# A change to a kernel

A Trainium2 kernel in Tile. Each change is traced through the code before it is run; then its result is given, and at the end why.

## The inputs

From the reference program:

~~~python
D_MODEL = 1024
BATCH = 1
SEQ = 1024
DEPTH = 1
ML_HEADS = 4
ML_DIM = 64
ML_WIDTH = ML_HEADS * ML_DIM
ML_CHUNK = 64
CONV_W = 4
DA_HEADS = 4
DA_QK_DIM = 32
DA_V_DIM = 2 * DA_QK_DIM
DA_WIDTH = DA_HEADS * DA_V_DIM
NSA_HEADS = 8
NSA_GROUPS = 2
NSA_REP = NSA_HEADS // NSA_GROUPS
NSA_DIM = 64
NSA_WIDTH = NSA_HEADS * NSA_DIM
NSA_KV = NSA_GROUPS * NSA_DIM
CMP_BLOCK = 32
CMP_STRIDE = 16
CMP_HIDDEN = 4 * NSA_DIM
SEL_BLOCK = 64
SEL_TOPK = 16
WINDOW = 512
Q_BLOCK = 128
D_MIX = ML_WIDTH + DA_WIDTH + NSA_WIDTH
D_FF = 4 * D_MODEL
EPS = 1e-6
FORCE_SCORE = 1e4
IN_SIZES = (ML_WIDTH, ML_WIDTH, ML_WIDTH, ML_WIDTH, ML_HEADS, ML_HEADS,
            2 * DA_HEADS * DA_QK_DIM, 2 * DA_HEADS * DA_QK_DIM, DA_WIDTH,
            NSA_WIDTH, NSA_KV, NSA_KV, NSA_KV, NSA_KV, NSA_KV, NSA_KV, 3 * NSA_HEADS)
IN_COLS = sum(IN_SIZES)
kernel_name = 'hybrid_mlstm_diffattn_nsa_block'
F32 = jnp.float32
_drawn_inputs = setup_inputs
def setup_inputs(seed: int = 0) -> dict:
    key = jax.random.key(seed)
    ks = jax.random.split(key, 18)
    def nrm(k, shape, scale):
        return jax.random.normal(k, shape, F32) * scale
    x = nrm(ks[0], (BATCH, SEQ, D_MODEL), 1.0)
    norm1 = 1.0 + nrm(ks[1], (DEPTH, D_MODEL), 0.02)
    w_in = nrm(ks[2], (DEPTH, D_MODEL, IN_COLS), D_MODEL ** -0.5)
    ml_conv = nrm(ks[3], (DEPTH, CONV_W, 2 * ML_WIDTH), CONV_W ** -0.5)
    ig_bias = nrm(ks[4], (DEPTH, ML_HEADS), 0.1)
    fg_bias = jnp.linspace(3.0, 6.0, ML_HEADS, dtype=F32)[None, :] + nrm(ks[5], (DEPTH, ML_HEADS), 0.01)
    ml_gate_bias = jnp.concatenate([ig_bias, fg_bias], axis=-1)
    ml_norm = 1.0 + nrm(ks[6], (DEPTH, ML_WIDTH), 0.02)
    da_lambda = nrm(ks[7], (DEPTH, 4, DA_QK_DIM), 0.1)
    da_norm = 1.0 + nrm(ks[8], (DEPTH, DA_WIDTH), 0.02)
    nsa_pe = nrm(ks[9], (DEPTH, 2, CMP_BLOCK, NSA_DIM), 0.1)
    nsa_w1 = nrm(ks[10], (DEPTH, 2, CMP_BLOCK * NSA_DIM, CMP_HIDDEN), (CMP_BLOCK * NSA_DIM) ** -0.5)
    nsa_w2 = nrm(ks[11], (DEPTH, 2, CMP_HIDDEN, NSA_DIM), CMP_HIDDEN ** -0.5)
    w_out = nrm(ks[12], (DEPTH, D_MIX, D_MODEL), D_MIX ** -0.5)
    norm2 = 1.0 + nrm(ks[13], (DEPTH, D_MODEL), 0.02)
    w_ff1 = nrm(ks[14], (DEPTH, D_MODEL, D_FF), D_MODEL ** -0.5)
    w_ff2 = nrm(ks[15], (DEPTH, D_FF, D_MODEL), D_FF ** -0.5)
    final_norm = 1.0 + nrm(ks[16], (D_MODEL,), 0.02)
    return {'x': x, 'norm1': norm1, 'w_in': w_in, 'ml_conv': ml_conv, 'ml_gate_bias': ml_gate_bias,
            'ml_norm': ml_norm, 'da_lambda': da_lambda, 'da_norm': da_norm, 'nsa_pe': nsa_pe,
            'nsa_w1': nsa_w1, 'nsa_w2': nsa_w2, 'w_out': w_out, 'norm2': norm2,
            'w_ff1': w_ff1, 'w_ff2': w_ff2, 'final_norm': final_norm}
def setup_inputs(seed=0):
    import zlib
    import numpy as np
    out = dict(_drawn_inputs(seed))
    spreads = {}
    factors = {'ml_norm': 83.631,
     'da_norm': 110.864,
     'nsa_pe': 38.638,
     'norm2': 12.252,
     'final_norm': 23.56,
     'nsa_w1': 3.465,
     'nsa_w2': 2.956}
    for name, (base, spread) in spreads.items():
        noise = np.random.default_rng([zlib.crc32(name.encode()), seed]).standard_normal(out[name].shape)
        drawn = base * np.exp(spread * noise) if base else spread * noise
        out[name] = jnp.asarray(drawn.astype(out[name].dtype))
    for name, factor in factors.items():
        out[name] = (out[name] * factor).astype(out[name].dtype)
    return out
~~~

## The kernel

This version passes the check below. Parts that the changes do not touch are left out, as marked.

~~~python
import math
from contextlib import ExitStack
import concourse.bass as bass
import concourse.tile as tile
from concourse import mybir
from concourse._compat import with_exitstack
F32 = mybir.dt.float32
F32R = mybir.dt.float32r
BF16 = mybir.dt.bfloat16
AF = mybir.ActivationFunctionType
ALU = mybir.AluOpType
AX = mybir.AxisListType
PSUM = bass.MemoryType.PSUM
P = 128
S = 1024
D = 1024
NT = S // P
KT = D // P
DFF = 4096
EPS = 1e-6
NEG = -1e30
LAM_INIT = 0.8 - 0.6 * math.exp(-0.3 * 0)
C_MLQ, C_MLK, C_MLV, C_MLO, C_MLI = 0, 256, 512, 768, 1024
C_DAQ, C_DAK, C_DAV = 1032, 1288, 1544
C_NSQ, C_KC, C_VC, C_KS, C_VS, C_KW, C_VW, C_NSG = 1800, 2312, 2440, 2568, 2696, 2824, 2952, 3080
def f32(ap):
    return ap.bitcast(F32)
# ... lines 28 to 48 left out
):
# ... lines 50 to 56 left out
    def rows_bc(src, n, off=0):
        return bass.AP(tensor=src.tensor, offset=src.offset + off, ap=[[0, P], [1, n]])
    const = ctx.enter_context(tc.tile_pool(name="const", bufs=1))
    sm = ctx.enter_context(tc.tile_pool(name="sm", bufs=3))
    up = ctx.enter_context(tc.tile_pool(name="up", bufs=32))
    mm = ctx.enter_context(tc.tile_pool(name="mm", bufs=6, space=PSUM))
    dr = ctx.enter_context(tc.tile_pool(name="dr", bufs=1, space=bass.MemoryType.DRAM))
    mix_d = dr.tile([2, S, 512], F32, name="mix_d")
    da_d = dr.tile([2, 2, 2, P, S], F32, name="da_d")
    nq_d = dr.tile([2, 4, P, S], F32, name="nq_d")
    act_d = dr.tile([4, DFF // (2 * P), P, 2, 512], F32, name="act_d")
    x2_d = dr.tile([S, D], F32, name="x2_d")
    UW = 1056
    def unit(name, shape=(P, 1024), dt=F32):
        v = up.tile([P, UW], dt, tag="u", name=name)[:, 0:math.prod(shape[1:])]
        return v.rearrange("p (a b) -> p a b", a=shape[1]) if len(shape) == 3 else v
    groups = {}
    turns = {}
    def bank(name, shape=(P, 512), tag="d"):
        ids = groups[tag]
        turns[tag] = turns.get(tag, -1) + 1
        i = ids[turns[tag] % len(ids)]
        return mm.tile(list(shape), F32, tag=f"p{i}", name=name, bufs=1)
    def set_banks(**g):
        groups.clear()
        groups.update(g)
# ... lines 83 to 96 left out
    def merged(*streams):
        res = []
        def rec(c, fn):
            return c, (lambda: res.append((c, fn)))
        merge(*[([rec(c, fn) for c, fn in st], w) for st, w in streams])
        return res
    def small(name, n, dt=F32, p=P, bufs=None):
        return sm.tile([p, n], dt, tag=name, name=name, bufs=bufs)
    def hi_lo(src, hi, lo, scale=1.0, eng=nc.vector):
        nc.scalar.activation(hi, src, AF.Copy, scale=scale)
        if scale == 1.0:
            eng.tensor_tensor(lo, src, f32(hi), op=ALU.subtract)
        else:
            nc.vector.scalar_tensor_tensor(lo, src, scale, f32(hi), op0=ALU.mult, op1=ALU.subtract)
    ident = const.tile([P, P], F32, name="ident")
# ... lines 112 to 114 left out
    identb = const.tile([P, P], BF16, name="identb")
    nc.vector.tensor_copy(identb, ident)
    mhalf = const.tile([P, 32], F32, name="mhalf")
    nc.vector.memset(mhalf, -0.5)
    sg0 = const.tile([P, 1], F32, name="sg0")
    tc.keep_in_program_order(nc.scalar.activation(sg0, mhalf[:, 0:1], AF.Sigmoid))
    def rstd_of(name, ss, n, width):
        v = small(name + "_v", n)
        nc.vector.tensor_scalar(v, ss, 1.0 / width, EPS, op0=ALU.mult, op1=ALU.add)
        r = small(name + "_r", n)
        nc.gpsimd.tensor_tensor(r, v, mhalf[:, :n], op=ALU.pow)
        return r
    def norm_pre(name, xt, g_bc, t):
        junk = unit(f"{name}_j{t}")
        ss = small("n_ss", 1)
        nc.scalar.activation(junk, xt, AF.Square, accum_out=ss)
        r = rstd_of("n", ss, 1, D)
        nc.vector.scalar_tensor_tensor(junk, xt, r[:, 0:1], g_bc, op0=ALU.mult, op1=ALU.mult)
        return junk
    def norm_post(name, xs, dst_hi, dst_lo, t):
        h, tt = t // 4, t % 4
        for z in range(2):
            pt = bank(f"{name}_pt{t}_{z}", (P, 4, P))
            for k in range(4):
                kt = 4 * z + k
                nc.tensor.transpose(pt[:, k, :], xs[:, kt * P:(kt + 1) * P], ident)
            his, los = ([d[h][2 * z + u][:, :, tt * P:(tt + 1) * P] for u in range(2)] for d in (dst_hi, dst_lo))
            for u in range(2):
                nc.scalar.copy(his[u], pt[:, 2 * u:2 * u + 2, :])
            for u in range(2):
                nc.vector.tensor_tensor(los[u], pt[:, 2 * u:2 * u + 2, :], f32(his[u]), op=ALU.subtract)
    def T_tiles(name):
        return [[unit(f"{name}{h}_{q}", (P, 2, 512), F32R) for q in range(4)] for h in range(2)]
# ... lines 148 to 150 left out
    xts = []
    def pin_load(dst, src):
        tc.keep_in_program_order(nc.sync.dma_start(dst, src))
    def load_x(t):
        xt = unit(f"x{t}")
        pin_load(xt, x[t * P:(t + 1) * P, :])
        xts.append(xt)
    load_x(0)
    pin_load(g1, rows_bc(norm1, D))
    def T_mov(tiles, kt, h):
        return tiles[h][kt // 2][:, kt % 2, :]
    def T_stat(tiles, kt, t):
        tt = t % 4
        return tiles[t // 4][kt // 2][:, kt % 2, tt * P:(tt + 1) * P]
    NA = 264
    o_sb = [unit(f"o{i}", (P, 4, 256)) for i in range(2)]
    dav, vsw = [], []
    gif = const.tile([P, NT, 8], F32, name="gif")
    gns = const.tile([P, NT, 24], F32, name="gns")
    wstk = ExitStack()
    wT = wstk.enter_context(tc.tile_pool(name="wT", bufs=2))
    mlstk = ExitStack()
    mlp = mlstk.enter_context(tc.tile_pool(name="mlp", bufs=2, side="right"))
    vaug = mlp.tile([P, NT, 4, 65], F32, name="vaug", bufs=1)
    nc.gpsimd.memset(vaug[:, :, :, 64:65], 1.0)
    gb = const.tile([P, 8], F32, name="gb")
    wg = mlp.tile([P, KT, 24], F32, name="wg", bufs=1)
# ... lines 178 to 180 left out
        def load():
            st["raw"] = [unit(f"{name}_raw{q}", (P, 4, NA)) for q in range(2)]
            for q in range(2):
                o = 0
                for c0, c in cols:
                    pin_load(st["raw"][q][:, :, o:o + c], w_in_r[:, 4 * q:4 * q + 4, c0:c0 + c])
                    o += c
        def split():
            st["w"] = [], []
            for q in range(2):
                wh = unit(f"{name}_hi{q}", (P, 4, NA), F32R)
                wl = unit(f"{name}_lo{q}", (P, 4, NA), F32R)
                hi_lo(st["raw"][q][:, :, 0:n], wh[:, :, 0:n], wl[:, :, 0:n], eng=nc.gpsimd if name == "pA" and q == 0 else nc.vector)
                if g0 is not None:
                    hi_lo(wg[:, 4 * q:4 * q + 4, g0:g0 + 8], wh[:, :, n:n + 8], wl[:, :, n:n + 8])
                st["w"][0].append(wh)
                st["w"][1].append(wl)
        def tok(t):
            wh, wl = st["w"]
            pt = bank(f"{name}_p{t}")
            i = 0
            for a, b in ((hTh, wh), (hTl, wh), (hTh, wl)):
                for kt in range(KT):
                    nc.tensor.matmul(pt[:, :NA], T_stat(a, kt, t), b[kt // 4][:, kt % 4, :], start=(i == 0), stop=(i == 23))
                    i += 1
            evac(t, pt)
        return [(0.1, load), (0.1, split)] + [(2.7, lambda t=t: tok(t)) for t in range(NT)]
    def evA(t, pt):
        nc.scalar.activation(o_sb[t // 4][:, t % 4, :], pt[:, 0:256], AF.Sigmoid)
        nc.vector.tensor_tensor(gif[:, t, :], pt[:, 256:264], gb, op=ALU.add)
    def evB(t, pt):
        nc.scalar.copy(vaug[:, t, :, 0:64], pt[:, :256].rearrange("p (h d) -> p h d", h=4))
        nc.vector.tensor_copy(gns[:, t, 0:8], pt[:, 256:264])
    def evC(t, pt):
        if t % 4 == 0:
            dav.append(unit(f"dav{t // 4}", (P, 4, 256)))
        nc.scalar.copy(dav[t // 4][:, t % 4, :], pt[:, :256])
        nc.vector.tensor_copy(gns[:, t, 8:16], pt[:, 256:264])
    def evD(t, pt):
        if t % 4 == 0:
            vsw.append(unit(f"vsw{t // 4}", (P, 4, 256)))
        nc.scalar.copy(vsw[t // 4][:, t % 4, 0:128], pt[:, 0:128])
        nc.vector.tensor_copy(vsw[t // 4][:, t % 4, 128:256], pt[:, 128:256])
        nc.vector.tensor_copy(gns[:, t, 16:24], pt[:, 256:264])
        if t == NT - 1:
            nc.scalar.activation(gns, gns, AF.Sigmoid)
# ... lines 227 to 235 left out
    def warm(n):
        for _ in range(n):
            tc.keep_in_program_order(nc.tensor.matmul(warm_ps, identb, identb[:, None, :].to_broadcast([P, 4, P]),
                                                      start=True, stop=True))
# ... lines 240 to 256 left out
    def proj_T(name, c0, evac):
        st = {}
        def load():
            st["raw"] = wT.tile([P, KT, P], F32, tag="raw", name=f"{name}_raw", bufs=2)
            (pin_load if name[:3] == "pml" else nc.sync.dma_start)(st["raw"], w_in_r[:, :, c0:c0 + P])
        def split():
            wh = wT.tile([P, KT, P], F32R, tag="hi", name=f"{name}_hi", bufs=2)
            wl = wT.tile([P, KT, P], F32R, tag="lo", name=f"{name}_lo", bufs=2)
            hi_lo(st["raw"], wh, wl)
            st["w"] = wh, wl
        def half(h):
            wh, wl = st["w"]
            pt = bank(f"{name}_p{h}")
            i = 0
            for kt in range(KT):
                for a, b in ((wh, hTh), (wl, hTh), (wh, hTl)):
                    nc.tensor.matmul(pt, a[:, kt, :], T_mov(b, kt, h), start=(i == 0), stop=(i == 23))
                    i += 1
            evac(h, pt)
        return [(0.1, load), (0.1, split), (5.2, lambda: half(0)), (5.2, lambda: half(1))]
    def run(tasks):
        for _, fn in tasks:
            fn()
# ... lines 280 to 296 left out
    cw = const.tile([P, 4, 4], F32, name="cw")
# ... lines 298 to 318 left out
    gml = mlp.tile([P, 256], F32, name="gml", bufs=1)
    nc.sync.dma_start(gml, rows_bc(ml_norm, 256))
    def head_norm(name, sq, y, dst, gain, n):
        nc.vector.tensor_tensor(sq, y, y, op=ALU.mult)
        ss = small(name + "_hs", n)
        nc.vector.tensor_reduce(ss, sq.rearrange("p (h d) -> p h d", h=n), axis=AX.X, op=ALU.add)
        r = rstd_of(name, ss, n, 64)
        y3 = y.rearrange("p (h d) -> p h d", h=n)
        (nc.gpsimd if name == "da" else nc.vector).tensor_tensor(y3, y3, r[:, :, None].to_broadcast([P, n, 64]), op=ALU.mult)
        nc.gpsimd.tensor_tensor(dst, y, gain, op=ALU.mult)
    tri = mlp.tile([P, P], F32, name="tri", bufs=1)
# ... lines 330 to 332 left out
    NR = NT * 4
    selr = mlp.tile([NR, NT], F32R, name="selr", bufs=1)
    sel = mlp.tile([NR, NT], F32, name="sel", bufs=1)
    nc.vector.tensor_reduce(sel, ident[0:NR, 0:NR].rearrange("p (c h) -> p c h", h=4), axis=AX.X, op=ALU.add)
    nc.vector.tensor_copy(selr, sel)
    hm = mlp.tile([NR, 4], F32, name="hm", bufs=1)
    nc.vector.tensor_reduce(hm, ident[0:NR, 0:NR].rearrange("p (c h) -> p h c", h=4), axis=AX.X, op=ALU.add)
    par = mlp.tile([NR, 2, 64], F32, name="par", bufs=1)
    nc.vector.tensor_reduce(par[:, :, 0:1], ident[0:NR, 0:NR].rearrange("p (n a) -> p a n", a=2), axis=AX.X, op=ALU.add)
    nc.vector.tensor_copy(par[:, :, 1:64], par[:, :, 0:1].to_broadcast([NR, 2, 63]))
    msk = mlp.tile([NR, 2 * NT], F32, name="msk", bufs=1)
    nc.vector.tensor_reduce(msk, ident[0:NR, 0:NR].rearrange("p (n a) -> p n a", a=2), axis=AX.X, op=ALU.add)
    def mrow(name, n=P, p=NR, dt=F32):
        return mlp.tile([p, n], dt, name=name, bufs=1)
    ipre = gif[:, :, 0:4]
    fpre = gif[:, :, 4:8]
    logf = mlp.tile([P, NT, 4], F32, name="logf", bufs=1)
    bu = mlp.tile([P, 2, NT, 4], F32, name="bu", bufs=1)
# ... lines 351 to 363 left out
    cmD = mlp.tile([NR, 2, 2, P], F32R, name="cmD", bufs=1)
    Cst = [mlp.tile([P, 2, 130], F32, name=f"Cst{i}", bufs=1) for i in range(2)]
# ... lines 366 to 368 left out
    cols = mlp.tile([P, 3, NT, 4], F32, name="cols", bufs=1)
    slast = mlp.tile([P, NT, 2], F32, name="slast", bufs=1)
    l_a = mlp.tile([P, NT, 4], F32, name="l_a", bufs=1)
    def pre_gates():
        nc.vector.tensor_scalar(l_a, fpre, -1.0, None, op0=ALU.mult)
        nc.vector.tensor_tensor(l_a, l_a, fpre, op=ALU.min)
        nc.scalar.activation(l_a, l_a, AF.Exp)
        nc.scalar.activation(l_a, l_a, AF.Ln, bias=1.0)
        nc.vector.tensor_scalar(logf, fpre, 0.0, None, op0=ALU.min)
        nc.vector.tensor_tensor(logf, logf, l_a, op=ALU.subtract)
    def pre_cumsum():
        pb_ = bank("mlb", tag="pre")
        nc.tensor.matmul(pb_[:, 0:NR], tri, logf.rearrange("p c h -> p (c h)"), start=True, stop=True)
        nc.vector.tensor_copy(bu[:, 0].rearrange("p c h -> p (c h)"), pb_[:, 0:NR])
        nc.vector.tensor_tensor(bu[:, 1], ipre, bu[:, 0], op=ALU.subtract)
    def pre_rows():
        pr = bank("mlr", tag="pre")
        nc.tensor.transpose(pr[0:NR, 0:P], bu[:, 0].rearrange("p c h -> p (c h)"), ident)
        nc.tensor.transpose(pr[0:NR, P:2 * P], bu[:, 1].rearrange("p c h -> p (c h)"), ident)
        nc.vector.tensor_copy(bT, pr[0:NR, 0:P])
        nc.vector.tensor_copy(uT, pr[0:NR, P:2 * P])
        nc.vector.tensor_tensor_scan(cmx, zrow, uT, -3.0e38, ALU.add, ALU.max)
        nc.vector.tensor_copy(gl[:, 0:1], bT[:, P - 1:P])
        nc.vector.tensor_copy(gl[:, 1:2], cmx[:, P - 1:P])
    def pre_stab():
        p1 = bank("mlp1", tag="pre")
        nc.tensor.transpose(p1[0:1, 0:NR], gl[:, 0:1], ident[0:NR, 0:NR])
        nc.tensor.transpose(p1[0:1, NR:2 * NR], gl[:, 1:2], ident[0:NR, 0:NR])
        nc.vector.tensor_copy(g1r, p1[0:1, 0:2 * NR])
        for c in range(NT - 1):
            a, b = slice(4 * c, 4 * c + 4), slice(4 * c + 4, 4 * c + 8)
            nc.vector.tensor_tensor(mrd[:, b], mp[:, a], g1r[:, NR + 4 * c:NR + 4 * c + 4], op=ALU.max)
            nc.vector.tensor_tensor(mp[:, b], f32(mrd[:, b]), g1r[:, a], op=ALU.add)
    def pre_weights():
        p2 = bank("mlp2", tag="pre")
        nc.tensor.transpose(p2[0:NR, 0:1], mp, ident[0:1, 0:1])
        nc.vector.tensor_copy(mcol[:, 0:1], p2[0:NR, 0:1])
        nc.vector.tensor_scalar(cm, cmx, mcol[:, 0:1], None, op0=ALU.max)
        nc.vector.tensor_scalar(mcol[:, 1:2], cmf[:, P - 1:P], -1.0, None, op0=ALU.mult)
        for h in range(4):
            nc.vector.tensor_scalar(cmD[:, h % 2, h // 2, :], cmf, hm[:, h:h + 1], None, op0=ALU.mult)
        nc.scalar.activation(er, cmf, AF.Exp, bias=mcol[:, 0:1], scale=-1.0)
        nc.scalar.activation(uT, uT, AF.Exp, bias=mcol[:, 1:2])
        nc.vector.tensor_tensor(bT, bT, cmf, op=ALU.add)
        nc.scalar.activation(bT, bT, AF.Exp, scale=-1.0)
    def pre_cols():
        pcol = bank("mlcol", tag="pre")
        for i, rows in enumerate((er, uT, bT)):
            nc.tensor.transpose(pcol[:, i * NR:(i + 1) * NR], rows, ident[0:NR, 0:NR])
        nc.vector.tensor_copy(cols.rearrange("p a c h -> p (a c h)"), pcol[:, 0:3 * NR])
        nc.vector.tensor_scalar(cols[:, 1], cols[:, 1], 0.125, None, op0=ALU.mult)
        nc.vector.tensor_scalar(msk, msk, er[:, P - 1:P], None, op0=ALU.mult)
        nc.tensor.matmul(pcol[:, 128:128 + 2 * NT], par.rearrange("p a m -> p (a m)"), msk, start=True, stop=True)
        nc.vector.tensor_copy(slast.rearrange("p c j -> p (c j)"), pcol[:, 128:128 + 2 * NT])
# ... lines 423 to 428 left out
    def ml_a(c):
# ... lines 430 to 436 left out
        Et = mlp.tile([P, 2, 2, P], F32, tag="E", name=f"E{c}", bufs=2)
# ... lines 438 to 442 left out
        Wt = mlp.tile([P, 2, 2, P], F32, tag="W", name=f"W{c}", bufs=2)
# ... lines 444 to 446 left out
        if c < NT - 1:
# ... lines 448 to 450 left out
            kw_ = mlp.tile([P, 4, 64], F32, tag="kw", name=f"kw{c}", bufs=2)
# ... lines 452 to 454 left out
    def ml_b(c):
# ... lines 456 to 479 left out
        num = mlp.tile([P, 4, 65], F32, tag="num", name=f"num{c}", bufs=2)
# ... lines 481 to 492 left out
        y = mlp.tile([P, 256], F32, tag="y", name=f"mly{c}", bufs=2)
# ... lines 494 to 497 left out
        head_norm("ml", mlp.tile([P, 256], F32, tag="sq", name=f"mlsq{c}", bufs=1), y, yv, gml, 4)
        nc.sync.dma_start(mix_d[0, c * P:(c + 1) * P, 0:256], yv)
    ml_tasks = [(2.0, lambda: ml_a(0))]
    for c in range(NT):
        if c + 1 < NT:
            ml_tasks.append((2.0, lambda c=c: ml_a(c + 1)))
        ml_tasks.append((2.2, lambda c=c: ml_b(c)))
    def proj_staged(nm, c0, dst, scale):
        d = {}
        def ev(h, pt):
            if h == 0:
                d["h"], d["l"] = unit(nm + "_sh", dt=F32R), unit(nm + "_sl", dt=F32R)
            hs = slice(512 * h, 512 * h + 512)
            hi_lo(pt, d["h"][:, hs], d["l"][:, hs], scale)
            if h == 1:
                nc.sync.dma_start(dst(0), f32(d["h"]))
                nc.sync.dma_start(dst(1), f32(d["l"]))
        return proj_T(nm, c0, ev)
    KH, KL = {}, {}
# ... lines 517 to 534 left out
        def ev(h, pt):
            if h == 0:
                raws[nm] = [unit(f"{nm}T{g}") for g in range(2)]
            for g in range(2):
                dst = raws[nm][g]
                r = slice(64 * g, 64 * g + 64)
                eng = nc.scalar.copy if g == 0 else nc.vector.tensor_copy
                eng(dst[0:64, 512 * h:512 * h + 512], pt[r, :])
                if h == 0:
                    eng(dst[64:128, 0:511], pt[r, 1:512])
                else:
                    eng(dst[64:128, 511:1023], pt[r, :])
        return proj_T(nm, c0, ev)
    NCB = 63
    w2c = mlp.tile([P, 2, 2, 64], F32, name="w2c", bufs=1)
    pe2 = const.tile([P, 2, 16], F32, name="pe2")
    kcs_h = const.tile([P, 2, 64], F32R, name="kcs_h")
    kcs_l = const.tile([P, 2, 64], F32R, name="kcs_l")
    vcs = const.tile([P, 2, 2, 64], F32, name="vcs")
    def cmp_setup():
        nc.sync.dma_start(w2c, nsa_w2[0].rearrange("v (k p) d -> p v k d", p=P))
        pe_raw = unit("pe_raw")[0:32, 0:P]
        nc.sync.dma_start(pe_raw, nsa_pe[0].rearrange("v (a b) d -> (v a) (b d)", b=2))
        pe_ps = bank("pe_ps", tag="pre")
        nc.tensor.transpose(pe_ps[:, 0:32], pe_raw, ident[0:32, 0:32])
        nc.vector.tensor_copy(pe2.rearrange("p a b -> p (a b)"), pe_ps[:, 0:32])
        nc.gpsimd.memset(vcs, 0.0)
    def compress(v, nm):
        st = {}
        w1v = nsa_w1[0, v].rearrange("(a p) f -> p a f", p=P)
        def part(a4):
# ... lines 566 to 575 left out
            for aa in range(4):
                a = 4 * a4 + aa
                blk = mlp.tile([P, 2 * NCB], F32, tag="blk", name=f"blk{nm}{a}", bufs=3)
# ... lines 579 to 641 left out
    mdiag = const.tile([P, P], BF16, name="mdiag")
# ... lines 643 to 645 left out
    mtail = const.tile([P, P], BF16, name="mtail")
# ... lines 647 to 649 left out
    mcmp = const.tile([P, NT, 64], BF16, name="mcmp")
# ... lines 651 to 653 left out
    ones32 = const.tile([P, 32], F32, name="ones32")
    nc.vector.memset(ones32, 1.0)
    dstk = ExitStack()
    wkd = dstk.enter_context(tc.tile_pool(name="wkd", bufs=2, side="right"))
    gda = wkd.tile([P, 256], F32, name="gda", bufs=1)
    nc.sync.dma_start(gda, rows_bc(da_norm, 256))
    nc.vector.tensor_scalar(gda, gda, 1.0 - LAM_INIT, None, op0=ALU.mult)
    def dtile(name, shape, tag, dt=F32):
        return wkd.tile(shape, dt, tag=tag, name=name, bufs={"big": 5, "hd": 3, "dq": 2}[tag])
    nlam = const.tile([P, 1], F32, name="nlam")
    def da_lam():
        lam_in = dtile("lam_in", [P, P], "hd")
        nc.sync.dma_start(lam_in, rows_bc(da_lambda, P))
        lam_p = dtile("lam_p", [P, P], "hd")
        l4 = lam_in.rearrange("p (a d) -> p a d", a=4)
        lp = lam_p[:, 0:64].rearrange("p (a d) -> p a d", a=2)
        nc.vector.tensor_tensor(lp, l4[:, 0:4:2, :], l4[:, 1:4:2, :], op=ALU.mult)
        lam_s = small("lam_s", 2, bufs=1)
        nc.vector.tensor_reduce(lam_s, lp, axis=AX.X, op=ALU.add)
        nc.scalar.activation(lam_s, lam_s, AF.Exp)
        nc.vector.tensor_tensor(nlam, lam_s[:, 1:2], lam_s[:, 0:1], op=ALU.subtract)
        nc.vector.tensor_scalar(nlam, nlam, -LAM_INIT, None, op0=ALU.add)
    dk = {}
    def da_keys(j):
        for jj in range(4):
            K = unit(f"dK{j}{jj}", dt=F32R)
            for b in range(2):
                src = da_d[1, j, b, 32 * jj:32 * jj + 32, :]
                nc.sync.dma_start(f32(K[64 * b:64 * b + 64]), bass.AP(tensor=src.tensor, offset=src.offset,
                                                                     ap=[[0, 2], [S, 32], [1, S]]))
            dk[4 * j + jj] = K
    def da_query(j, qt, st):
        Q = dtile(f"dQ{j}_{qt}", [P, 4, P], "dq", F32R)
        for i in range(4):
            src = da_d[0, j, i % 2, :, qt * P:(qt + 1) * P]
            nc.sync.dma_start(f32(Q[32 * i:32 * i + 32]), bass.AP(tensor=src.tensor, offset=src.offset,
                                                                 ap=[[S, 32], [32 * S, 4], [1, P]]))
        st["Q"] = Q
    def da_score(j, qt, hh, st):
# ... lines 693 to 698 left out
        for m in range(2):
            mp_ = 4 * j + 2 * hh + m
            Q, K = st["Q"][:, 2 * hh + m, :], dk[mp_]
# ... lines 702 to 746 left out
    def da_fin(j, qt, st):
        po = st["po"]
        oT = dtile(f"daoT{j}_{qt}", [P, P], "hd")
        nc.scalar.copy(oT, po[:, 0:P])
        nc.tensor.transpose(po[:, P:2 * P], oT, ident)
        y = dtile(f"day{j}_{qt}", [P, 3, P], "hd")
        nc.vector.tensor_tensor(y[:, 0].rearrange("p (h d) -> p h d", h=2), po[:, P:2 * P].rearrange("p (h d) -> p h d", h=2),
                                st["rden"][:, :, None].to_broadcast([P, 2, 64]), op=ALU.mult)
        head_norm("da", y[:, 1], y[:, 0], y[:, 2], gda[:, P * j:P * (j + 1)], 2)
        nc.sync.dma_start(mix_d[0, qt * P:(qt + 1) * P, 256 + P * j:256 + P * (j + 1)], y[:, 2])
# ... lines 757 to 769 left out
    x2 = {}
    wo = {}
    def wo_load(kt):
        raw = unit(f"wor{kt}")
        nc.sync.dma_start(raw, w_out_r[:, kt, :])
        hi, lo = unit(f"woh{kt}", dt=F32R), unit(f"wol{kt}", dt=F32R)
        hi_lo(raw, hi, lo, eng=nc.gpsimd if kt < 4 else nc.vector)
        wo[kt] = hi, lo
# ... lines 778 to 801 left out
    def wo_tasks(part, ts):
        return [(4.0, lambda t=t: wo_part(part, t)) for t in ts]
    def wo_loads(part):
        return [(0.5, lambda k=k: wo_load(4 * part + k)) for k in range(4)]
# ... lines 806 to 808 left out
    d0 = da_tasks(0)
    da = d0[:-8] + [(0.1, lambda: da_keys(1))] + d0[-8:] + da_tasks(1)
    CUT = 10
    merge((tq, 1.0), (da[:-CUT], 1.0))
    wstk.close()
    nstk = ExitStack()
    wkn = nstk.enter_context(tc.tile_pool(name="wkn", bufs=2))
    def ntile(name, shape, tag):
        return wkn.tile(shape, F32, tag=tag, name=name, bufs={"pt": 3, "acc": 4, "hc": 3, "ot": 2, "y": 3}[tag])
    CC = 2.0
    CB, CN = "w", 1
    ns_st = [dict() for _ in range(NT)]
    def ns_q(qt):
        st = ns_st[qt]
        st["y"] = ntile(f"yns{qt}", [P, 512], "y")
        QS = unit(f"QS{qt}", (P, 8, P), F32R)
        M2 = unit(f"M2{qt}", (P, 8, P), F32R)
        for dst, z in ((QS[0:64], 0), (QS[64:128], 1), (M2[0:64], 0)):
            src = nq_d[z, 0, :, qt * P:(qt + 1) * P]
            nc.sync.dma_start(f32(dst), bass.AP(tensor=src.tensor, offset=src.offset,
                                                ap=[[S, 64], [64 * S, 8], [1, P]]))
        st["QS"], st["M2"] = QS, M2
# ... lines 831 to 833 left out
    def ns_cmp_score(qt, i):
        st = ns_st[qt]
        if i == 0:
            st["c"] = bank(f"nsc{qt}", tag="ch")
            nc.tensor.matmul(st["c"].rearrange("p (h c) -> p h c", h=8), identb,
                             mcmp[:, qt, None, :].to_broadcast([P, 8, 64]), start=True, stop=False)
        h, z = i // 2, i % 2
        nc.tensor.matmul(st["c"][:, h * 64:(h + 1) * 64], st["QS"][:, h, :], (kcs_h, kcs_l)[z][:, h // 4, :],
                         start=False, stop=(i == 15))
    def ns_cmp(qt):
        st = ns_st[qt]
        gt = gns[:, qt, :].rearrange("p (h b) -> p h b", b=3)
        sps = st["c"]
        nmc = small("nmc", 8)
        nc.vector.tensor_reduce(nmc, sps.rearrange("p (h c) -> p h c", h=8), axis=AX.X, op=ALU.max, negate=True)
        nc.vector.tensor_scalar(nmc, nmc, 1e29, None, op0=ALU.min)
        pc = ntile(f"pc{qt}", [P, 8, 64], "hc")
# ... lines 851 to 863 left out
        py = bank(f"nscy{qt}", tag="ch")
        for j in range(4):
            nc.tensor.matmul(py[:, j * P:(j + 1) * P], pcT[:, j, :], vcs[:, j // 2].rearrange("p a d -> p (a d)"),
                             start=True, stop=True)
        nc.scalar.copy(st["y"], py)
    def ns_range(br, qt):
        k0 = 0 if br == "s" else max(0, qt - 4)
        return k0, qt + 1 - k0
    def ns_max(qt):
        st = ns_st[qt]
        tasks = []
        cs = [(0.1, lambda i=i: ns_cmp_score(qt, i)) for i in range(16)]
        for bi, br in enumerate(("s", "w")):
            k0, nk = ns_range(br, qt)
            kl = nk * P
            for pi, off in enumerate(range(0, kl, 512)):
                w = min(512, kl - off)
                nb = 512 // w
                def piece(h0, bi=bi, br=br, pi=pi, off=off, w=w, nb=nb, k0=k0, kl=kl):
# ... lines 883 to 886 left out
                    mk = []
                    if br == "w" and qt >= 4 and off == 0:
                        mk.append((0, mtail))
                    if off + w == kl:
                        mk.append((w - P, mdiag))
                    for i, h in enumerate(hs):
                        nc.tensor.matmul(m3[:, i, :], st["QS"][:, h, :], KH[br, h // 4][:, k0 * P + off:k0 * P + off + w],
                                         start=(i == 0), stop=(i == n - 1 and not mk))
                        if br == CB:
                            for _ in range(CN if w >= 256 else 0):
                                if cs:
                                    cs.pop(0)[1]()
                    for z, (c0, m) in enumerate(mk):
                        nc.tensor.matmul(m3[:, :, c0:c0 + P], identb, m[:, None, :].to_broadcast([P, n, P]),
                                         start=False, stop=(z == len(mk) - 1))
                    dst = (st["nm"] if pi == 0 else st["nm2"])[:, 8 * bi + h0:8 * bi + h0 + n]
                    nc.vector.tensor_reduce(dst, m3, axis=AX.X,
                                            op=ALU.max, negate=True)
                    if pi == 1 and h0 + n >= 8:
                        a = st["nm"][:, 8 * bi:8 * bi + 8]
                        nc.vector.tensor_tensor(a, a, st["nm2"][:, 8 * bi:8 * bi + 8], op=ALU.min)
                for h0 in range(0, 8, nb):
                    tasks.append((0.42 * w * min(nb, 8) / 1000.0 + 0.05, lambda h0=h0, f=piece: f(h0)))
        def rows():
            pt = bank(f"nsr{qt}", tag="rw")
            nc.tensor.transpose(pt[0:16, 0:P], st["nm"], ident)
            mr = small("ns_mr", P, F32R, 16, bufs=1)
            nc.vector.tensor_copy(mr, pt[0:16, 0:P])
            for bi in range(2):
                nc.sync.dma_start(f32(st["M2"][64 + bi:65 + bi, :, :]), f32(mr[8 * bi:8 * bi + 8, :]))
        tasks.append((0.15, rows))
        return [(0.05, lambda: ns_q(qt))] + tasks + [(CC + 0.05, lambda: (run(cs), ns_cmp(qt)))]
    def ns_attn(qt):
        st = ns_st[qt]
        units = [(bi, br, k) for bi, br in enumerate(("s", "w")) for k in range(ns_range(br, qt)[1])]
        tasks = []
        def score(bi, br, k):
# ... lines 924 to 926 left out
            for g in range(2):
                gs = slice(4 * g, 4 * g + 4)
                s_ = bank(f"nst{br}{qt}_{k}_{g}", tag="st")
                nc.tensor.matmul(s_, KL[br, g][0:66, ks], st["M2"][0:66, gs, :], start=True, stop=False)
                nc.tensor.matmul(s_, KH[br, g][:, ks], st["QS"][:, gs, :], start=False, stop=True)
                nc.scalar.activation(pT[:, g, :], s_, AF.Exp)
            pv = pT.rearrange("p g (r q) -> p (g r) q", r=4)
            if k == nk - 1:
                nc.gpsimd.affine_select(out=pv, in_=pv, compare_op=ALU.is_ge, fill=0.0, base=0,
                                        pattern=[[0, 8], [1, P]], channel_multiplier=-1)
            if br == "w" and qt >= 4 and k == 0:
                nc.gpsimd.affine_select(out=pv, in_=pv, compare_op=ALU.is_gt, fill=0.0, base=0,
                                        pattern=[[0, 8], [-1, P]], channel_multiplier=1)
# ... lines 940 to 965 left out
        for i, u in enumerate(units):
            tasks.append((0.9, lambda u=u: score(*u)))
            if i > 0:
                tasks.append((1.1, lambda u=units[i - 1]: pv_(*u)))
        tasks.append((0.9, lambda u=units[-1]: pv_(*u)))
        return tasks
    def ns_fin(qt):
# ... lines 973 to 975 left out
        for i, (br, g) in enumerate((b, g) for b in ("s", "w") for g in range(2)):
            nc.tensor.matmul(pd[32 * i:32 * i + 32, :], ones32, st["acc", br][g], start=True, stop=True)
        dsb = ntile(f"dsb{qt}", [P, 4, P], "hc")
        nc.scalar.copy(dsb.rearrange("p r q -> p (r q)"), pd)
# ... lines 980 to 996 left out
    ORDER = list(range(NT))[::-1]
# ... lines 998 to 1003 left out
    FIN = 2
    FC = 256
    ff_first = []
    def ff_early(i):
        raw, hi, lo = (dtile(f"f1{z}0_{i}", [P, 4, FC], "big", F32 if z == "r" else F32R) for z in "rhl")
        nc.sync.dma_start(raw, w1_r[:, 4 * i:4 * i + 4, 0:FC])
        hi_lo(raw, hi, lo)
        ff_first.append((hi, lo))
    FE = 6
    t0, t1 = [t for t in range(NT) if t not in T0], list(ORDER)
    for i, qt in enumerate(ORDER):
        cur = ns_attn(qt)
        if i > 0:
            cur.insert(min(FIN, len(cur)), (3.0, lambda q=ORDER[i - 1]: ns_fin(q)))
        if i + 1 < NT:
            cur = merged((cur, 1.0), (ns_max(ORDER[i + 1]), 1.0))
        fill = []
        fill += wo_tasks(0, [t0.pop(0) for _ in range(F0[i]) if t0])
        if not t0 and F0[i]:
            fill += wo_loads(1)
        fill += wo_tasks(1, [t1.pop(0) for _ in range(F1[i])])
        if i == FE:
            fill += [(0.5, lambda z=z: ff_early(z)) for z in range(2)]
        merge((cur, 1.0), ([(6.0, lambda: None)] + fill, 1.0))
    ns_fin(ORDER[-1])
    run(wo_tasks(1, t1))
# ... lines 1030 to 1034 left out
    for t in ORDER:
        xs = norm_pre("n2", x2[t], g2, t)
        nc.gpsimd.dma_start(x2_d[t * P:(t + 1) * P, :], x2[t])
        if h2h[t // 4][0] is None:
            for q in range(4):
                h2h[t // 4][q] = unit(f"h2h{t // 4}_{q}", (P, 2, 512), F32R)
# ... lines 1041 to 1044 left out
    ffp = ctx.enter_context(tc.tile_pool(name="ffp", bufs=1))
    ffq = None
    NF = DFF // FC
    rings = {"w": [5, 4, 0], "t": [2, 0, 0], "s": [4, 0, 0], "f": [0, 7, 0]}
    def ring(kind, name, shape, dt=F32):
        r = rings[kind]
        i = r[2] % (r[0] if ffq is None else r[0] + r[1])
        r[2] += 1
        return (ffp if i < r[0] else ffq).tile(list(shape), dt, tag=f"{kind}{i}", name=name, bufs=1)
    def ff_load(c):
        raws = []
        for i in range(2):
            r = unit(f"f1r{c}_{i}", (P, 4, FC))
            nc.sync.dma_start(r, w1_r[:, 4 * i:4 * i + 4, c * FC:(c + 1) * FC])
            raws.append(r)
        return raws
    def act_out(c, z, a):
        nc.gpsimd.dma_start(act_d[z // 2, c, :, z % 2], a)
    def act_blocks(c, a):
        (a11, a21), (a12, a22) = a
        ss = ring("t", f"as{c}", (P, 2, 512))
        nc.vector.tensor_tensor(ss[:, 0], a21, a22, op=ALU.add)
        nc.vector.tensor_tensor(a21, a11, a21, op=ALU.subtract)
        nc.vector.tensor_tensor(ss[:, 1], ss[:, 0], a11, op=ALU.subtract)
        s4 = ring("s" if ffq is None else "f", f"a4{c}", (P, 512))
        nc.vector.tensor_tensor(s4, a12, ss[:, 1], op=ALU.subtract)
        nc.gpsimd.dma_start(act_d[0, c], ss)
        act_out(c, 3, a21)
        act_out(c, 6, s4)
    ACT_AT = ((5, None), (4, 2))
    def ff1_plain(c, w):
        acts = [[None, None], [None, None]]
        for m in range(2):
            for h in (1, 0):
                pt = bank(f"ff1_{c}_{m}_{h}")
                i = 0
                for kt in range(KT):
                    wh, wl = (w[kt // 4][z][:, kt % 4, m * P:(m + 1) * P] for z in range(2))
                    for a, b in ((wh, h2h), (wl, h2h), (wh, h2l)):
                        nc.tensor.matmul(pt, a, T_mov(b, kt, h), start=(i == 0), stop=(i == 23))
                        i += 1
                r_ = ring("s" if ffq is None else "f", f"fr{c}{m}{h}", (P, 512))
                nc.scalar.activation(r_, pt, AF.Relu)
                nc.scalar.activation(r_, r_, AF.Square)
                acts[m][1 - h] = r_
                if ACT_AT[m][1 - h] is not None:
                    act_out(c, ACT_AT[m][1 - h], r_)
        act_blocks(c, acts)
    B11, B21, B12, B22 = ((h2h[h][2 * z:2 * z + 2], h2l[h][2 * z:2 * z + 2]) for h in (1, 0) for z in range(2))
    T1, T2, T3, T4 = (([], []) for _ in range(4))
    def side_split(t, dst, name):
        hi, lo = unit(f"{name}h{len(dst[0])}", (P, 2, 512), F32R), unit(f"{name}l{len(dst[0])}", (P, 2, 512), F32R)
        hi_lo(t, hi, lo)
        dst[0].append(hi)
        dst[1].append(lo)
    def ff_sides(u):
        def diff(name, a, b):
            t = ring("t", f"{name}{u}", (P, 2, 512))
            nc.vector.tensor_tensor(t, f32(a[0][u]), f32(b[0][u]), op=ALU.subtract)
            nc.vector.tensor_tensor(t, t, f32(b[1][u]), op=ALU.subtract)
            nc.vector.tensor_tensor(t, t, f32(a[1][u]), op=ALU.add)
            return t
        def less(a, t):
            nc.vector.tensor_tensor(t, f32(a[0][u]), t, op=ALU.subtract)
            nc.vector.tensor_tensor(t, t, f32(a[1][u]), op=ALU.add)
        side_split(diff("T3", B22, B12), T3, "T3")
        t = diff("T1", B12, B11)
        side_split(t, T1, "T1")
        less(B22, t)
        side_split(t, T2, "T2")
        less(B21, t)
        side_split(t, T4, "T4")
    def ff_prep(c, raws):
        a11, a21 = (raws[0][:, :, m * P:(m + 1) * P] for m in range(2))
        a12, a22 = (raws[1][:, :, m * P:(m + 1) * P] for m in range(2))
        s1, s2, s3, s4 = (ring("s", f"fs{z}_{c}", (P, 4, P)) for z in range(4))
        nc.vector.tensor_tensor(s1, a21, a22, op=ALU.add)
        nc.vector.tensor_tensor(s2, s1, a11, op=ALU.subtract)
        nc.vector.tensor_tensor(s3, a11, a21, op=ALU.subtract)
        nc.vector.tensor_tensor(s4, a12, s2, op=ALU.subtract)
        res = []
        for z, src in enumerate((a11, a12, s2, s3, a22, s1, s4)):
            w = ring("w", f"fw{c}_{z}", (P, 2, 4, P), F32R)
            hi_lo(src, w[:, 0], w[:, 1])
            res.append(w)
        return res
    def ff1_fast(c, ws):
        def prod(z, b):
            pt = bank(f"ff1_{c}_{z}")
            w = ws[z]
            i = 0
            for kt in range(4):
                for x_, y_ in ((0, 0), (1, 0), (0, 1)):
                    nc.tensor.matmul(pt, w[:, x_, kt, :], b[y_][kt // 2][:, kt % 2, :], start=(i == 0), stop=(i == 11))
                    i += 1
            return pt
        def sum_(pt, s_, dst=None):
            if dst is None:
                dst = ring("f", f"fn{c}", (P, 512))
            nc.vector.tensor_tensor(dst, s_, pt, op=ALU.add)
            return dst
        a = [[None, None], [None, None]]
        def out_(m, blk, c_):
            nc.scalar.activation(c_, c_, AF.Relu)
            nc.scalar.activation(c_, c_, AF.Square)
            a[m][blk] = c_
            if ACT_AT[m][blk] is not None:
                act_out(c, ACT_AT[m][blk], c_)
        u1 = ring("f", f"fu{c}", (P, 512))
        nc.scalar.copy(u1, prod(0, B11))
        out_(0, 0, sum_(prod(1, B21), u1))
        u2 = sum_(prod(2, T2), u1)
        u3 = sum_(prod(3, T3), u2)
        out_(1, 0, sum_(prod(4, T4), u3))
        p5 = prod(5, T1)
        out_(1, 1, sum_(p5, u3, u3))
        sum_(p5, u2, u2)
        out_(0, 1, sum_(prod(6, B22), u2, u2))
        act_blocks(c, a)
    NP = 3
    w = ff_first
    for c in range(NP):
        ff1_plain(c, w)
        if c == 0:
            dstk.close()
            ffq = ctx.enter_context(tc.tile_pool(name="ffq", bufs=1, side="right"))
        raws = ff_load(c + 1)
        if c + 1 < NP:
            w = []
            for r in raws:
                hi, lo = (ring("w", f"f1{z}{c + 1}_{len(w)}", (P, 4, FC), F32R) for z in "hl")
                hi_lo(r, hi, lo)
                w.append((hi, lo))
            ff_sides(c)
    ws = ff_prep(NP, raws)
    for c in range(NP, NF):
        if c + 1 < NF:
            raws = ff_load(c + 1)
        ff1_fast(c, ws)
        if c + 1 < NF:
            ws = ff_prep(c + 1, raws)
    set_banks(d=range(8))
    w2_f = w2_r.rearrange("p (c m) n -> p c m n", m=2)
    def ff2_load(z, c):
        ar = ring("w", f"ar{z}_{c}", (P, 1024))
        if z == 3:
            nc.sync.dma_start(ar[:, 0:512], act_d[z, c, :, 0])
            nc.sync.dma_start(ar[:, 512:1024], w2_f[:, c, 1, 512:1024])
            t = [unit(f"ab{y}{c}", dt=F32R) for y in "hl"]
            hi_lo(ar, *t)
            return [[v[:, 512 * i:512 * i + 512] for v in t] for i in range(2)]
        nc.sync.dma_start(ar, act_d[z, c].rearrange("p a q -> p (a q)"))
        w = ring("w", f"wr{z}_{c}", (P, 1024))
        if z == 0:
            nc.sync.dma_start(w, w2_f[:, c, 0])
            o = ring("w", f"wo{z}_{c}", (P, 1024))
            nc.sync.dma_start(o[:, 0:512], w2_f[:, c, 1, 512:1024])
            nc.vector.tensor_tensor(w[:, 0:512], w[:, 512:1024], w[:, 0:512], op=ALU.subtract)
            nc.vector.tensor_tensor(w[:, 512:1024], o[:, 0:512], w[:, 0:512], op=ALU.subtract)
        elif z == 1:
            nc.sync.dma_start(w, w2_f[:, c, 0])
            o = ring("w", f"wo{z}_{c}", (P, 1024))
            nc.sync.dma_start(o, w2_f[:, c, 1])
            nc.vector.tensor_tensor(w, w, o, op=ALU.subtract)
            nc.vector.tensor_tensor(w[:, 0:512], w[:, 0:512], w[:, 512:1024], op=ALU.subtract)
        else:
            nc.sync.dma_start(w[:, 0:512], w2_f[:, c, 1, 0:512])
            nc.sync.dma_start(w[:, 512:1024], w2_f[:, c, 0, 0:512])
        res = []
        for src, nm in ((ar, "a"), (w, "b")):
            t = [unit(f"{nm}{z}{y}{c}", dt=F32R) for y in "hl"]
            hi_lo(src, *t)
            res.append(t)
        return res
    def ff2(z, ops, banks, first, last):
        n = 1 if z == 3 else 2
        for p in range(n):
            for t in range(4):
                i = 0
                for (a, b) in ops:
                    for y, x_ in ((0, 0), (1, 0), (0, 1)):
                        nc.tensor.matmul(banks[4 * p + t], a[y][:, 512 * p + t * P:512 * p + t * P + P],
                                         b[x_][:, 512 * p:512 * p + 512], start=first and i == 0,
                                         stop=last and i == 3 * len(ops) - 1)
                        i += 1
                if last:
                    ff2_join(z, p, t, banks[4 * p + t])
    TH = [[4 + t for t in range(4)], list(range(4))]
    C = {}
    tmp = {}
    pin = tc.keep_in_program_order
    def ff2_join(z, p, t, pt):
        c11, c12 = (x2[TH[0][t]][:, 512 * n:512 * n + 512] for n in range(2))
        c21, c22 = (x2[TH[1][t]][:, 512 * n:512 * n + 512] for n in range(2))
        def add(dst, src, op=ALU.add, eng=nc.vector):
            return eng.tensor_tensor(dst, dst, src, op=op)
        if z == 0 and p == 0:
            tmp[t] = unit(f"tmp{t}", (P, 2, 512))
            nc.scalar.copy(tmp[t][:, 0], pt)
        elif z == 0:
            v = tmp[t]
            nc.scalar.copy(v[:, 1], pt)
            add(v[:, 0], pt)
            for dst, src in ((c21, v[:, 1]), (c12, v[:, 0]), (c22, v[:, 0])):
                add(dst, src, eng=nc.gpsimd)
        elif z == 1 and p == 0:
            add(c21, pt, ALU.subtract)
        elif z == 1:
            add(c22, pt, ALU.subtract)
            add(c21, pt, ALU.subtract)
        elif z == 2 and p == 0:
            add(c11, pt)
        elif z == 2:
            v = tmp[t] = unit(f"tmq{t}")[:, 0:512]
            nc.scalar.copy(v, pt)
            add(c11, pt)
            for dst in (c12, c21, c22):
                add(dst, v, eng=nc.gpsimd)
        else:
            pin(add(c12, pt))
            fin_sq(TH[0][t], 1)
            if t > 0:
                fin_rstd(TH[0][t - 1])
                fin_out(TH[0][t - 1], *((1,) if t < 3 else (2, (0,))))
    gf = unit("gf")
    nc.sync.dma_start(gf, rows_bc(final_norm, D))
    fin_st = {}
    def fin_sq(t, n):
        ns_ = slice(512 * n, 512 * n + 512)
        if n == 0:
            fin_st[t] = unit(f"fj{t}"), small("da_nm", 2, bufs=8)
        junk, ss = fin_st[t]
        nc.scalar.activation(junk[:, ns_], x2[t][:, ns_], AF.Square, scale=1.0 / math.sqrt(D), accum_out=ss[:, n:n + 1])
    def fin_rstd(t, pin=pin):
        junk, ss = fin_st[t]
        v = small("n_v", 1)
        pin(nc.vector.scalar_tensor_tensor(v, ss[:, 0:1], EPS, ss[:, 1:2], op0=ALU.add, op1=ALU.add))
        rs = small("n_r", 1)
        nc.gpsimd.tensor_tensor(rs, v, mhalf[:, 0:1], op=ALU.pow)
        fin_st[t] = junk, rs
    def fin_out(t, parts, which=None, pin=pin):
        junk, rs = fin_st[t]
        w = D // parts
        for n in which or range(parts):
            ns_ = slice(w * n, w * n + w)
            pin(nc.vector.scalar_tensor_tensor(junk[:, ns_], x2[t][:, ns_], rs[:, 0:1], gf[:, ns_], op0=ALU.mult, op1=ALU.mult))
            nc.sync.dma_start(out[t * P:(t + 1) * P, ns_], junk[:, ns_])
    nch = DFF // FC
    groups2 = [(z, [c]) for z in range(4) for c in range(nch)]
    groups2 = groups2[:-4] + [(3, list(range(nch - 4, nch)))]
    ops = [ff2_load(*(groups2[0][0], c)) for c in groups2[0][1]]
    for t in TH[0] + TH[1]:
        x2[t] = unit(f"x2b_{t}")
    for i, (z, cs) in enumerate(groups2):
        nxt = [ff2_load(groups2[i + 1][0], c) for c in groups2[i + 1][1]] if i + 1 < len(groups2) else None
        if i == 4:
            for t in TH[0] + TH[1]:
                nc.sync.dma_start(x2[t], x2_d[t * P:(t + 1) * P, :])
        if cs[0] == 0:
            banks = [bank(f"ff2_{z}_{j}") for j in range(4 if z == 3 else 8)]
        ff2(z, ops, banks, cs[0] == 0, cs[-1] == nch - 1)
        ops = nxt
        if z == 3 and 2 <= cs[0] < 6:
            t = cs[0] - 2
            fin_sq(TH[0][t], 0)
            t = TH[1][t]
            fin_sq(t, 0)
            fin_sq(t, 1)
            fin_rstd(t, pin=lambda ins: ins)
            fin_out(t, 1, pin=lambda ins: ins)
    l = TH[0][-1]
    fin_rstd(l)
    fin_out(TH[0][-2], 2, (1,))
    fin_out(l, 2)
_INS = ['x', 'norm1', 'w_in', 'ml_conv', 'ml_gate_bias', 'ml_norm', 'da_lambda', 'da_norm', 'nsa_pe',
        'nsa_w1', 'nsa_w2', 'w_out', 'norm2', 'w_ff1', 'w_ff2', 'final_norm']
_OUTS = [((1, 1024, 1024), 'float32')]
def kernel(**inputs):
    import numpy as _np
    import concourse.bacc as _bacc
    import concourse.tile as _tile
    from concourse import mybir as _mybir
    from concourse.bass_utils import run_bass_kernel_spmd as _run
    nc = _bacc.Bacc("TRN2", target_bir_lowering=False, num_devices=1)
    arrays, args = {}, []
    for name in _INS:
        a = _np.ascontiguousarray(inputs[name])
        arrays[f"in_{name}_dram"] = a
        args.append(nc.dram_tensor(f"in_{name}_dram", a.shape, _mybir.dt.from_np(a.dtype), kind="ExternalInput").ap())
    for i, (shape, dtype) in enumerate(_OUTS):
        dt = _mybir.dt.from_np(_np.dtype(dtype))
        args.append(nc.dram_tensor(f"out_{i}_dram", shape, dt, kind="ExternalOutput").ap())
    with _tile.TileContext(nc) as tc:
        kernel_body(tc, *args)
    r = _run(nc, [arrays], core_ids=[0])
    return r.results[0]["out_0_dram"]
~~~

## The check

Each version is built for the chip and then run in the instruction-level simulator with its race detector on. The run must end, and the outputs must be finite and agree with the reference within bounds. A version can fail by a data race, a semaphore race, a deadlock, NaN or inf, wrong values, a read of memory that it has not written, or a refusal by the build. The simulator fills memory that was never written with NaN and refuses most reads of bytes that still belong to an earlier tile. Tile gives a tile its slot at its first write; tiles of one tag take their slots in the order in which the code first writes them, while other ready work may be reordered; a deadlock over slots is found when the kernel is built.

## Change 1, to the kernel above

~~~diff
--- before.py
+++ after.py
@@ -1060,19 +1060,19 @@
         return raws
     def act_out(c, z, a):
         nc.gpsimd.dma_start(act_d[z // 2, c, :, z % 2], a)
-    def act_blocks(c, a):
+    def act_blocks(c, a, plain=False):
         (a11, a21), (a12, a22) = a
-        ss = ring("t", f"as{c}", (P, 2, 512))
+        ss = ring("w" if plain else "t", f"as{c}", (P, 2, 512))
         nc.vector.tensor_tensor(ss[:, 0], a21, a22, op=ALU.add)
         nc.vector.tensor_tensor(a21, a11, a21, op=ALU.subtract)
         nc.vector.tensor_tensor(ss[:, 1], ss[:, 0], a11, op=ALU.subtract)
-        s4 = ring("s" if ffq is None else "f", f"a4{c}", (P, 512))
+        s4 = ring("w", f"a4{c}", (P, 2, 512))[:, 0] if plain else ring("f", f"a4{c}", (P, 512))
         nc.vector.tensor_tensor(s4, a12, ss[:, 1], op=ALU.subtract)
         nc.gpsimd.dma_start(act_d[0, c], ss)
         act_out(c, 3, a21)
         act_out(c, 6, s4)
     ACT_AT = ((5, None), (4, 2))
-    def ff1_plain(c, w):
+    def ff1_plain(c, w, side=()):
         acts = [[None, None], [None, None]]
         for m in range(2):
             for h in (1, 0):
@@ -1086,10 +1086,12 @@
                 r_ = ring("s" if ffq is None else "f", f"fr{c}{m}{h}", (P, 512))
                 nc.scalar.activation(r_, pt, AF.Relu)
                 nc.scalar.activation(r_, r_, AF.Square)
+                if side:
+                    side.pop(0)()
                 acts[m][1 - h] = r_
                 if ACT_AT[m][1 - h] is not None:
                     act_out(c, ACT_AT[m][1 - h], r_)
-        act_blocks(c, acts)
+        act_blocks(c, acts, True)
     B11, B21, B12, B22 = ((h2h[h][2 * z:2 * z + 2], h2l[h][2 * z:2 * z + 2]) for h in (1, 0) for z in range(2))
     T1, T2, T3, T4 = (([], []) for _ in range(4))
     def side_split(t, dst, name):
@@ -1107,13 +1109,15 @@
         def less(a, t):
             nc.vector.tensor_tensor(t, f32(a[0][u]), t, op=ALU.subtract)
             nc.vector.tensor_tensor(t, t, f32(a[1][u]), op=ALU.add)
-        side_split(diff("T3", B22, B12), T3, "T3")
-        t = diff("T1", B12, B11)
-        side_split(t, T1, "T1")
-        less(B22, t)
-        side_split(t, T2, "T2")
-        less(B21, t)
-        side_split(t, T4, "T4")
+        def first():
+            t.append(diff("T1", B12, B11))
+            side_split(t[0], T1, "T1")
+        def then(a, dst, name):
+            less(a, t[0])
+            side_split(t[0], dst, name)
+        t = []
+        return [lambda: side_split(diff("T3", B22, B12), T3, "T3"), first, lambda: then(B22, T2, "T2"),
+                lambda: then(B21, T4, "T4")]
     def ff_prep(c, raws):
         a11, a21 = (raws[0][:, :, m * P:(m + 1) * P] for m in range(2))
         a12, a22 = (raws[1][:, :, m * P:(m + 1) * P] for m in range(2))
@@ -1164,7 +1168,7 @@
     NP = 3
     w = ff_first
     for c in range(NP):
-        ff1_plain(c, w)
+        ff1_plain(c, w, ff_sides(c) if c < 2 else ())
         if c == 0:
             dstk.close()
             ffq = ctx.enter_context(tc.tile_pool(name="ffq", bufs=1, side="right"))
@@ -1175,7 +1179,6 @@
                 hi, lo = (ring("w", f"f1{z}{c + 1}_{len(w)}", (P, 4, FC), F32R) for z in "hl")
                 hi_lo(r, hi, lo)
                 w.append((hi, lo))
-            ff_sides(c)
     ws = ff_prep(NP, raws)
     for c in range(NP, NF):
         if c + 1 < NF:
@@ -1297,15 +1300,14 @@
         x2[t] = unit(f"x2b_{t}")
     for i, (z, cs) in enumerate(groups2):
         nxt = [ff2_load(groups2[i + 1][0], c) for c in groups2[i + 1][1]] if i + 1 < len(groups2) else None
-        if i == 4:
-            for t in TH[0] + TH[1]:
-                nc.sync.dma_start(x2[t], x2_d[t * P:(t + 1) * P, :])
+        if 5 <= i < 5 + NT:
+            nc.sync.dma_start(x2[i - 5], x2_d[(i - 5) * P:(i - 4) * P, :])
         if cs[0] == 0:
             banks = [bank(f"ff2_{z}_{j}") for j in range(4 if z == 3 else 8)]
         ff2(z, ops, banks, cs[0] == 0, cs[-1] == nch - 1)
         ops = nxt
-        if z == 3 and 2 <= cs[0] < 6:
-            t = cs[0] - 2
+        if z == 3 and 6 <= cs[0] < 10:
+            t = cs[0] - 6
             fin_sq(TH[0][t], 0)
             t = TH[1][t]
             fin_sq(t, 0)
~~~

### Trace

1. The diff, hunk by hunk.
   - `act_blocks(c, a, plain=False)`: for plain chunks `ss` moves from ring "t" to ring "w", and `s4` becomes the first half of a (P, 2, 512) tile of ring "w". Fast chunks take `s4` from "f".
   - `ff1_plain(c, w, side=())`: after the two activations of each of the four (m, h) rounds, one callable of `side` is run. It then calls `act_blocks(c, acts, True)`.
   - `ff_sides(u)`: instead of running, it returns four callables (T3; T1; T2; T4). These touch ring "t" and tag "u".
   - The plain loop passes `ff_sides(c)` for c = 0, 1 into `ff1_plain`, and the call `ff_sides(c)` after the weight split is removed.
   - Second FFN phase: the `x2` reloads are spread over i = 5..12. The early `fin_sq`/`fin_rstd`/`fin_out` work moves from `cs[0]` 2..5 to 6..9.

2. Ring "w" by hand. `"w": [5, 4, 0]` gives modulus 5 before `ffq` exists and 9 after.
   - Chunk 0: as0 takes w0 and a40 takes w1.
   - The weights for chunk 1 take w2, w3, w4, w5.
   - Chunk 1: as1 takes w6, a41 takes w7. The weights for chunk 2 take w8, w0, w1, w2.
   - Chunk 2: as2 takes w3, a42 takes w4.
   - `ff_prep(3)` takes w5, w6, w7, w8, w0, w1, w2.
   - Do these overwrite live tiles? w0 and w1 held as0 and a40, whose only readers are the DMAs of `act_out` and `act_d[0, c]`. w2 to w5 held chunk-1 weights, read by `ff1_plain(1)`. w8, w0, w1, w2 held chunk-2 weights, read by `ff1_plain(2)`, issued before `ff_prep(3)`. Every earlier reader is earlier in the code, so Tile can order each reuse. All tiles are 1024 fp32 (4 KiB), so the slot sizes stay.

3. Rings "t", "s" and "f". `"t": [2, 0, 0]`: T3 of u = 0 takes t0 and T1 takes t1. T1's tile is rewritten by both `less` calls and last read by the T4 split, then u = 1 repeats on t0 and t1. as3 comes later on t0. No plain `ss` falls between T1 and T4. In chunk 0 the four `r_` tiles fill s0..s3 once. In later plain chunks `r_` takes "f" tiles, of which there are seven.

4. Names and closures in `ff_sides`. `t = []` is bound before the return, `first` appends `diff(...)`, and `then` reads `t[0]`. `diff` and `less` each have a local `t`. The order T3, T1, T2, T4 is that of the old body. For c = 2, `()` is falsy and nothing is popped. Four rounds consume four callables, so both T lists get entries 0 and 1.

5. Slots of tag "u". `up` has `bufs=32` and `unit` always uses `tag="u"`, so all units compete for 32 slots.
   - `h2h[t // 4][q] = unit(...)` for q in 0..3 and two halves: 8 units.
   - The creating line of `h2l` is left out. `ff1_plain` reads it through `T_mov(b, kt, h)` for every kt and both h, and `B11..B22` slice it exactly like `h2h`, so it also consists of 8 tiles (P, 2, 512), 32 KiB in all.
   - Could those eight be outside `up`? The printed pools already use 32 × 4224 B = 132 KiB for `up`, 20 + 8 + 8 = 36 KiB for `ffp`, and 16 + 14 = 30 KiB for `ffq`: 198 KiB, before `const` and `sm`. The Trainium skill's SBUF page gives about 208 KiB usable per partition on trn2. A further 32 KiB does not fit next to these, so `h2l` must occupy "u" slots. That makes 16 units.

6. Lifetime of those 16. `ff1_plain(2)` multiplies with `h2h` and `h2l` at kt 0..7 for h = 1 and h = 0, so all sixteen live until its matmuls. Only after that do the four tiles of B12 lose their last reader, since `ff1_fast` uses B11, B21, B22 but not B12.

7. Side tiles. Each `side_split` makes two units. Four calls for each u give 8, and u = 0, 1 gives 16. `ff1_fast` reads T1..T4 in every chunk from 3 to 15 through `b[y_][kt // 2]`, so these stay live from their first write to the end of the fast chunks.

8. The old order, as a check of the count.
   - `ff_load(1)` made 2 raws, released by their split, then `ff_sides(0)`: 16 + 8 = 24 live.
   - `ff_load(2)`: 26, and its raws were released by `hi_lo`. Then `ff_sides(1)`: 16 + 16 = 32, exactly full.
   - `ff_load(3)` waited until `ff1_plain(2)` freed B12. That chunk's weights were already split into ring "w", so it could run. The count agrees with `bufs=32`.

9. The new order.
   - `ff1_plain(0)` with sides 0: 16 + 8 = 24.
   - `ff_load(1)`: 26, back to 24 after the split.
   - `ff1_plain(1)` with sides 1: 24 + 8 = 32. All slots are held.
   - Now `ff_load(2)` runs `r = unit(f"f1r{c}_{i}", (P, 4, FC))` and `nc.sync.dma_start(r, ...)`, twice. Can any slot be freed for it? Raws of chunk 1 are gone already and counted as such. The T tiles are needed by the fast chunks. The h2 tiles are needed by `ff1_plain(2)`.
   - `ff1_plain(2)` needs `w`, written by `hi_lo(r, hi, lo)` from these very raws. So the load waits for a "u" slot, the slot waits for `ff1_plain(2)`, and `ff1_plain(2)` waits for the load.

10. Could the scheduler escape by placing the chunk-2 raws before the last side tiles? Tiles of one tag are first written in code order, and T4's two units for u = 1 are written in the last round of `ff1_plain(1)`, ahead of `ff_load(2)`. No escape remains. The cycle does not depend on timing, since 32 holders are fixed by the code.

11. Remaining hunks. The reload of `x2[i - 5]` covers 0..7 at i = 5..12, while the first `ff2_join` comes with `cs[-1] == 15` of z = 0, at i = 15, so every tile is loaded before being read. `x2_d` was written in the norm loop. The final work at `cs[0]` 6..9 uses `TH[1]` rows and the first half of `TH[0]`, last changed at z = 2; groups with `cs[0]` 0..11 of z = 3 are single, so four trips happen. `fin_out` for `TH[0]` is called from z = 3 joins at the last group, after these. These lines add nothing before the stall.

12. Weighing. Ring reuse, closures and the moved reloads close. The certain fault is the exhaustion of tag "u" at `ff_load(2)`: all 32 slots are held by 16 h2 and 16 T tiles, and the only release lies behind the load. The one omitted line this uses, the creation of `h2l`, is fixed by the byte total. Such a cycle over slots should be found when the kernel is built, as a deadlock.

Verdict before the run: it deadlocks (chance of passing: 4 in 100).

### Result

The version deadlocked.

~~~text
DeadlockException: Deadlock detected!
Tile f1r2_0_8305 (needed by I-8306, InstDMACopy from kernel.py::1058) is waiting for a slot of tag 'u' of pool 'up' (bufs=32); all of that tag's slots are held by T1h0_8054, T1h1_8222, T1l0_8055, T1l1_8223, T2h0_8088, T2h1_8256, T2l0_8089, T2l1_8257, T3h0_8017, T3h1_8185, T3l0_8018, T3l1_8186, T4h0_8123, T4h1_8291, T4l0_8124, T4l1_8292, h2h0_0_7874, h2h0_1_7876, h2h0_2_7878, h2h0_3_7880, h2h1_0_7758, h2h1_1_7760, h2h1_2_7762, h2h1_3_7764, h2l0_0_7875, h2l0_1_7877, h2l0_2_7879, h2l0_3_7881, h2l1_0_7759, h2l1_1_7761, h2l1_2_7763, h2l1_3_7765.
If the tiles on a line above must be live at the same time, raise bufs= for their tag or give some of them another tag.
  line 1339, in kernel: with _tile.TileContext(nc) as tc:
~~~

## Trying a fix

Step 9 found this: `f1r2_0` waits while the message's 32 holders, 16 T tiles and 16 `h2h`/`h2l` tiles, fill tag `u` with `bufs=32`. The repair must keep the second eight T tiles behind `ff_load(2)`, so the side work shifts by one plain chunk.

~~~diff
--- before.py
+++ after.py
@@ -1169,5 +1169,5 @@
     w = ff_first
     for c in range(NP):
-        ff1_plain(c, w, ff_sides(c) if c < 2 else ())
+        ff1_plain(c, w, ff_sides(c - 1) if c > 0 else ())
         if c == 0:
             dstk.close()
~~~

Live units are now 24 after `ff1_plain(1)`, 26 with the chunk-2 raws, 24 after their split and 32 in `ff1_plain(2)`. The raws of chunk 3 follow when B12's four tiles lose their last readers there. Both T lists still get two entries before `ff1_fast(3)`, and ring numbers and space totals stay. The remaining risk is a fault hidden in the `w` reuse or the spread `x2` reloads; both close by count, which leaves a pass likely. Chance of passing: 89 in 100.

The patched version passed the check.

The pass confirms that the patch cures the fault for the check; the patched version was not run on a chip. It adds no extra order, but gives up side work in chunk 0. The second eight T tiles "must keep" behind the load overstates it: holding back one pair would free the two slots. "Both T lists" is wrong: `T1` to `T4` hold two lists each, eight in all. No hunk was tested alone.

## Why change 1 failed

The deciding rule is stated with the check: tiles of one tag are first written in code order, so the raws cannot go ahead of T tiles that stand before them in the code. When all slots of a tag are held and the release of each depends on the waiter, none comes free. Before the change, `ff_sides(1)` stood after `ff_load(2)` and the split of its raws, so 24 slots were held and eight were free when the load came.

On a chip. The build stops while the instructions are being ordered, so no program exists and nothing reaches a chip.

The trace in hindsight. The verdict was right, by the real cause. Step 9 decided it, with step 10 closing the reordering escape; step 8 explains why the old order fitted.

One clause of step 2 is false: the DMAs are not the only readers of `as0`, since the subtractions that write `ss[:, 1]` and `s4` read it too. Both stand earlier in the code than the reuse, so the conclusion of that step holds. Step 4 miscounts with "both T lists": there are eight lists, and each gets entries 0 and 1. Step 11 places every `fin_out` for `TH[0]` in the joins, but those for its last row and for the second half of the row before it stand after the loop; they too come after the moved work, so its conclusion holds.

Step 5 rested on a left-out line, the creation of `h2l`, and inferred its place from the byte total. The message settles that doubt, since it lists eight `h2l` tiles among the holders of tag `u`. Steps 2 to 4 and 11, apart from what steps 3 and 4 say of which chunk runs which sides, concern code that the patched version keeps, and it passed the check.

To carry over. When a change moves the first writes of long-lived tiles ahead of another tile of the same tag, count the held slots at that tile's first write and check whether enough slots are free, or can be released without anything that depends on that write.
